# A change to a kernel

A Trainium2 kernel in raw Bass. Each change is traced through the code before it is run; then its result is given, and at the end why.

## The inputs

From the reference program:

~~~python
D_MODEL = 1024
BATCH = 1
SEQ = 256
DEPTH = 1
HEAD_DIM = 64
ATTN_HEADS = 8
ATTN_WIDTH = ATTN_HEADS * HEAD_DIM
ROPE_DIM = HEAD_DIM // 4
ROPE_THETA = 500000.0
DILATED_PATTERNS = ((128, 1), (512, 4), (2048, 16))
HG_HEADS = 4
HG_EXPAND = 128
HG_VDIM = 128
HG_KDIM = HG_HEADS * HG_EXPAND
HG_WIDTH = HG_HEADS * HG_VDIM
HG_CHUNK = 64
MIX_WIDTH = ATTN_WIDTH + HG_WIDTH
IN_SIZES = (ATTN_WIDTH, ATTN_WIDTH, ATTN_WIDTH, HG_KDIM, HG_KDIM, HG_WIDTH, HG_WIDTH)
IN_COLS = sum(IN_SIZES)
D_FF = 2816
EPS = 1e-6
NEG_INF = -1e30
DEPTH_2 = 2
CHUNK = 64
D_A = D_MODEL // 2
S5_H = 16
S5_G = D_A // S5_H
S5_P = 64
DT_MIN = 1e-3
DT_MAX = 1e-1
D_B = D_MODEL - D_A
POOL_WINDOWS = (2, 4, 8, 16)
POOL_GROUPS = len(POOL_WINDOWS)
POOL_C = D_B // POOL_GROUPS
SB_HEADS = 16
SB_HEAD_DIM = D_MODEL // SB_HEADS
SB_BLOCK = 128
N_EXPERTS = 16
N_EXPERT_GROUPS = 4
EXPERTS_PER_GROUP = N_EXPERTS // N_EXPERT_GROUPS
TOP_K = 2
D_EXPERT = 512
PLE_DIM = 256
LN_EPS = 1e-5
F32 = jnp.float32
def setup_inputs(seed=0):
    out = dict(first_inputs(seed))
    for name, value in second_inputs(seed + 1).items():
        if name != "x":
            out[name + "_2"] = value
    return out
def setup_inputs(seed=0):
    import zlib
    import numpy as np
    out = dict(_drawn_inputs(seed))
    spreads = {}
    factors = {'q_norm': 3.985,
     'k_norm': 4.227,
     's5_lambda_re_2': 64.0,
     's5_b_re_2': 3.438,
     'ffn2_norm': 3.438,
     's5_b_im_2': 6.584,
     's5_c_re_2': 2.778,
     's5_c_im_2': 3.234,
     'ln_ffn_g_2': 2.814,
     'ln_ffn_b_2': 2.954}
    for name, (base, spread) in spreads.items():
        noise = np.random.default_rng([zlib.crc32(name.encode()), seed]).standard_normal(out[name].shape)
        drawn = base * np.exp(spread * noise) if base else spread * noise
        out[name] = jnp.asarray(drawn.astype(out[name].dtype))
    for name, factor in factors.items():
        out[name] = (out[name] * factor).astype(out[name].dtype)
    return out
~~~

## The kernel

This version passes the check below. Parts that the changes do not touch are left out, as marked.

~~~python
from contextlib import ExitStack, nullcontext
import math
import numpy as np
import concourse.bass as bass
from concourse import mybir
from concourse.alu_op_type import AluOpType as ALU
F32 = mybir.dt.float32
I32 = mybir.dt.int32
F32R = mybir.dt.float32r
ACT = mybir.ActivationFunctionType
AX = mybir.AxisListType.X
T = 256
D = 1024
ALPHA = 4 ** 0.25
CAP = 64
RING = 8
SPLIT = 4
EXTRA = 6
SCOLS = 2048
GROUPS = 11
# ... lines 21 to 27 stand in the diff
    at, out = 0, {}
    for name, n in table:
        out[name] = (at, n)
        at += n
    return out, at
class Line:
    def __init__(self, sem):
        self.sem, self.n = sem, 0
class Signal:
# ... lines 37 to 44 left out
    def mark(self, *key, by=1):
        self.line.n += by
        self.value[key] = self.line.n
        return self.line.sem, by
    def at(self, *key):
        return self.line.sem, self.value.get(key, 1)
    def now(self):
        return self.line.sem, self.line.n
# ... lines 53 to 63 left out
def build(nc, a):
    ctx = ExitStack()
    with ctx:
        base = -(-nc.sbuf_base // 512) * 512
        mem = [0]
        def place(name, at, cols, dt=F32):
            return nc.alloc_sbuf_tensor_at(name, [128, cols], dt, offset=base + 4 * at)[:, :]
        def sb(name, cols, dt=F32):
            at = mem[0]
            mem[0] += -(-cols // 16) * 16
            return place(name, at, cols, dt)
        ring = sb("ring", (RING + SPLIT) * SCOLS)
        halves = place("halves", mem[0] - (RING + SPLIT) * SCOLS, (RING + SPLIT) * SCOLS, F32R)
        xs_at = mem[0]
        Xs = sb("Xs", 2048)
        XN = sb("XN", 2048)
        XNr = place("XNr", mem[0] - 2048, 2048, F32R)
# ... lines 81 to 91 left out
        rest = -(-mem[0] // 128) * 128
        rest_cols = (nc.sbuf_usable_end - base) // 4 - rest
        FB = 9728
        HS, HF = place("HS", rest + FB, 1024), place("HF", rest + FB + 1024, 1024)
        HTh, HTl = place("HTh", rest + FB + 2048, 1024, F32R), place("HTl", rest + FB + 3072, 1024, F32R)
        TMP = place("TMP", rest + FB + 4096, 2048)
        n_phase = [0]
        def phase(start=0):
            n_phase[0] += 1
            at, tag = [start], f"p{n_phase[0]}_"
            def carve(cols, dt=F32):
                at[0] += cols
                assert at[0] <= rest_cols, (at, rest_cols)
                return place(f"{tag}{at[0]}", rest + at[0] - cols, cols, dt)
            carve.at = at
            return carve
        banks = [ctx.enter_context(nc.psum_tensor(f"pb{i}", [128, 512], F32)) for i in range(8)]
# ... lines 109 to 114 left out
        def signal(name, on=None):
            return Signal(on or line(name))
        def par(name, lo=0, n=None):
            o, w = po[name]
            return PR[:, o + lo:o + lo + (w - lo if n is None else n)]
# ... lines 120 to 123 left out
        X3 = Xs[:, :].rearrange("p (t d) -> p t d", t=2)
        XN3 = XN[:, :].rearrange("p (t d) -> p t d", t=2)
        XT3 = [x.rearrange("p (k t) -> p k t", k=8) for x in (XTh, XTl)]
        small_at = [0]
        def small(n):
            at = small_at[0]
            small_at[0] += n
            assert small_at[0] <= 704
            return SM[:, at:at + n]
# ... lines 133 to 140 left out
        plan, index, whole = [], {}, set()
# ... lines 142 to 225 left out
        def act_split(e, c, upto):
            for n in range(c.split, min(upto + 1, len(plan))):
                if n not in whole:
                    e.wait_ge(land[home[n]], landed[n])
                    if high_gone[n] >= 0:
                        e.wait_ge(*used.at(high_gone[n]))
                    e.copy(split_of(n)[0], raw_of(n)).then_inc(*high.mark(n))
                c.split = n + 1
        def dve_split(e, c, upto):
            for n in range(c.split, min(upto + 1, len(plan))):
                if n not in whole:
                    h, l = split_of(n)
                    e.wait_ge(*high.at(n))
                    e.tensor_tensor(l, raw_of(n), h.bitcast(F32), ALU.subtract).then_inc(*low.mark(n))
                c.split = n + 1
# ... lines 241 to 266 left out
        turned, xt_high, xt_low, x_new = signal("turned"), signal("xt_high"), signal("xt_low"), signal("x_new")
        def dve_rms(e, c, key, add):
            for t in range(2):
# ... lines 270 to 273 left out
                e.wait_ge(*c.chain.now())
                e.tensor_scalar(r, ss[:, t:t + 1], 1.0 / D, 1e-6, ALU.mult, ALU.add).then_inc(*mean_sq.mark(key, t))
            for t in range(2):
                r = rs[:, t:t + 1]
                e.wait_ge(*root.at(key, t))
                e.reciprocal(r, r).then_inc(*c.chain.mark())
                e.wait_ge(*c.chain.now())
                e.tensor_scalar(XN3[:, t, :], X3[:, t, :], r, None, ALU.mult).then_inc(*xn.mark(key, t))
        def act_root(e, key):
            for t in range(2):
                r = rs[:, t:t + 1]
                e.wait_ge(*mean_sq.at(key, t))
                e.activation(r, r, ACT.Sqrt).then_inc(*root.mark(key, t))
        def pe_turn(e, key, src3, ready, between=None):
            for t in range(2):
                if t and between:
                    between()
                e.wait_ge(*ready(t))
                for kp in range(4):
                    for k in range(2):
                        i = e.transpose(banks[4 + kp][:, k * 256 + t * 128:k * 256 + t * 128 + 128],
                                        src3[:, t, (2 * kp + k) * 128:(2 * kp + k + 1) * 128], ident)
                    if t:
                        i.then_inc(*turned.mark(key, kp))
        def act_xt(e, key, weight):
            for kp in range(4):
                P = banks[4 + kp]
                e.wait_ge(*turned.at(key, kp))
                if weight is None:
                    e.copy(XTh[:, kp * 512:kp * 512 + 512], P[:, :]).then_inc(*xt_high.mark(key, kp, 0))
                else:
                    for k in range(2):
                        i = 2 * kp + k
                        e.activation(XT3[0][:, i, :], P[:, k * 256:k * 256 + 256], ACT.Copy,
                                     scale=weight[:, i:i + 1]).then_inc(*xt_high.mark(key, kp, k))
        def dve_xt(e, key, weight):
            for kp in range(4):
                P = banks[4 + kp]
                if weight is None:
                    f = slice(kp * 512, kp * 512 + 512)
                    e.wait_ge(*xt_high.at(key, kp, 0))
                    e.tensor_tensor(XTl[:, f], P[:, :], XTh[:, f].bitcast(F32), ALU.subtract).then_inc(*xt_low.mark(key, kp))
                else:
                    e.wait_ge(*xt_high.at(key, kp, 1))
                    for k in range(2):
                        i = 2 * kp + k
                        r = e.scalar_tensor_tensor(XT3[1][:, i, :], P[:, k * 256:k * 256 + 256], weight[:, i:i + 1],
                                                   XT3[0][:, i, :].bitcast(F32), ALU.mult, ALU.subtract)
                    r.then_inc(*xt_low.mark(key, kp))
        acc_half = signal("acc_half")
        def dve_add(e, key, t, ready, scale_x, scale_acc, first=0):
# ... lines 325 to 332 left out
            e.wait_ge(*x_new.now())
# ... lines 334 to 346 left out
        def pe_ffn(e, f):
            def up(n):
# ... lines 349 to 352 left out
                for half in range(2):
                    for k in range(8):
                        if n == 0 and half == 0 and k % 2 == 0:
                            e.wait_ge(*xt_low.at(f.key, k // 2))
# ... lines 357 to 395 left out
        def dve_ffn(e, c, f, aside):
            for g in range(f.groups):
                if g in aside:
                    aside[g]()
                for n in (2 * g, 2 * g + 1):
# ... lines 401 to 405 left out
                    e.tensor_tensor(f.hT[1][:, n % f.slots, :], hf, f.hT[0][:, n % f.slots, :].bitcast(F32),
                                    ALU.subtract).then_inc(*f.h_low.mark(f.key, n))
# ... lines 408 to 426 left out
        def pe_proj(e, key, rhs3, P, fresh=None):
            blk, W = weights(e, key, k=8)
            for c in range(2):
                for k in range(8):
                    if fresh and c == 0 and k % 2 == 0:
                        e.wait_ge(*xt_low.at(fresh, k // 2))
# ... lines 433 to 436 left out
        def pe_tok(e, name, b0, b1, fresh=None, between=None):
            for half in range(2):
                blk, W = weights(e, (name, half), k=4)
                for t, b in ((0, b0), (1, b1)):
                    for k in range(4):
                        if fresh and t == 0 and k % 2 == 0:
                            e.wait_ge(*xt_low.at(fresh, 2 * half + k // 2))
# ... lines 444 to 460 left out
        def act_constants(e):
            e.wait_ge(l_par, 16)
            e.copy(rwh[:, 0:128], par("rw"))
            e.activation(rwh[:, 128:240], par("rw", 0, 112), ACT.Copy, scale=0.0).then_inc(*rw_high.mark())
# ... lines 465 to 469 left out
        def dve_constants(e, c):
            e.wait_ge(*rw_high.at())
            e.tensor_tensor(rwl[:, 0:128], par("rw"), rwh[:, 0:128].bitcast(F32), ALU.subtract)
            e.tensor_scalar(rwl[:, 128:240], par("rw", 0, 112), 0.0, None, ALU.mult).then_inc(*rw_low.mark())
            e.tensor_tensor(lm, lbv[:, 0, :], lbv[:, 1, :], ALU.max).then_inc(*c.chain.mark())
            e.wait_ge(*c.chain.now())
            e.tensor_tensor(l0, lbv[:, 0, :], lm, ALU.subtract)
            e.tensor_tensor(l1, lbv[:, 1, :], lm, ALU.subtract).then_inc(*lb_sub.mark())
            e.wait_ge(*lb_exp.at())
            e.tensor_tensor(l1, l0, l1, ALU.add).then_inc(*c.chain.mark())
            e.wait_ge(*c.chain.now())
            e.reciprocal(l1, l1).then_inc(*c.chain.mark())
            e.wait_ge(*c.chain.now())
            e.tensor_tensor(lbs, l0, l1, ALU.mult).then_inc(*c.chain.mark())
            e.wait_ge(*c.chain.now())
# ... lines 485 to 674 left out
        def act_mix(e, c):
# ... lines 676 to 684 left out
            e.activation(E2, G, ACT.Exp, scale=-1.0).then_inc(*g_exp.mark("E2"))
# ... lines 686 to 690 left out
            for i in range(2):
                for half in range(2):
                    act_split(e, c, index[("w_tok", i), half] + SPLIT - 1 + (half == 0))
                for t in range(2):
# ... lines 695 to 698 left out
                    e.activation(hs3[i][:, t, :], hs3[i][:, t, :], ACT.Sqrt).then_inc(*qk_root.mark(i, t))
# ... lines 700 to 703 left out
            def turned_qk(i, scale):
                for gp in range(2):
                    e.wait_ge(*qk_turned.at(i, gp))
                    e.activation(qkT[i][:, gp * 512:gp * 512 + 512], turned_bank(i, gp)[:, :], ACT.Copy,
                                 scale=scale).then_inc(*qkt_kept.mark(i, gp))
# ... lines 709 to 720 left out
            def values(hp):
                e.wait_ge(*att_v.at(2 * hp + 1))
                e.copy(XT3[0][:, hp, :], banks[6 + hp % 2][:, 0:256]).then_inc(*mix_high.mark("pv", hp))
# ... lines 724 to 733 left out
            def roots():
                e.wait_ge(*rec_mean.at())
                e.activation(rss, rss, ACT.Sqrt).then_inc(*rec_root.mark())
            def rec_xt():
                for hp in range(2):
                    e.wait_ge(*rec_turned.at(hp))
                    e.activation(XTh[:, (4 + 2 * hp) * 256:(6 + 2 * hp) * 256], banks[1 - hp][:, :], ACT.Copy,
                                 scale=par("hgn")).then_inc(*mix_high.mark("rec", hp))
# ... lines 742 to 774 left out
        def dve_mix(e, c):
            for g in range(2):
                dve_split(e, c, index["w_hf", g] + SPLIT)
            e.wait_ge(*lb_done.now())
# ... lines 779 to 789 left out
            e.wait_ge(*scan_done.now())
            e.tensor_tensor(Gt16, gl.to_broadcast([128, 16, 64]), G16, ALU.subtract).then_inc(*g_left.mark())
# ... lines 792 to 800 left out
            for i in range(2):
                for half in range(2):
                    dve_split(e, c, index[("w_tok", i), half] + SPLIT - 1 + (half == 0))
                for t in range(2):
                    e.wait_ge(*qk_sq.at(i, t))
                    e.tensor_reduce(hs3[i][:, t, :], q4[i][:, t, :, :], AX, ALU.add).then_inc(*c.chain.mark())
                    e.wait_ge(*c.chain.now())
# ... lines 808 to 810 left out
                    e.reciprocal(hs3[i][:, t, :], hs3[i][:, t, :]).then_inc(*c.chain.mark())
                    e.wait_ge(*c.chain.now())
# ... lines 813 to 824 left out
            def scaled(h):
                p = PB[h % NP]
                e.wait_ge(*att_exp.at(h))
                e.reciprocal(aden[:, 2 * h:2 * h + 2], aden[:, 2 * h:2 * h + 2]).then_inc(*c.chain.mark())
                e.wait_ge(*c.chain.now())
# ... lines 830 to 832 left out
            def values(hp):
                e.wait_ge(*mix_high.at("pv", hp))
                e.tensor_tensor(XT3[1][:, hp, :], banks[6 + hp % 2][:, 0:256], XT3[0][:, hp, :].bitcast(F32),
                                ALU.subtract).then_inc(*mix_low.mark("pv", hp))
# ... lines 837 to 842 left out
            def states(n):
# ... lines 844 to 847 left out
                else:
                    e.wait_ge(*state_n.now())
# ... lines 850 to 856 left out
            def gated():
                e.wait_ge(*rec_root.at())
                e.reciprocal(rss, rss).then_inc(*c.chain.mark())
                e.wait_ge(*c.chain.now())
# ... lines 861 to 866 left out
            def rec_xt():
                for hp in range(2):
                    f = slice((4 + 2 * hp) * 256, (6 + 2 * hp) * 256)
                    e.wait_ge(*mix_high.at("rec", hp))
                    e.scalar_tensor_tensor(XTl[:, f], banks[1 - hp][:, :], par("hgn"), XTh[:, f].bitcast(F32), ALU.mult,
                                           ALU.subtract).then_inc(*mix_low.mark("rec", hp))
# ... lines 873 to 901 left out
        def pool_mix(e, c):
# ... lines 903 to 905 left out
            for i in range(2):
                for t in range(2):
# ... lines 908 to 911 left out
                    e.wait_ge(*c.chain.now())
# ... lines 913 to 920 left out
                    e.wait_ge(*c.chain.now())
                    e.tensor_tensor(x1, R[0], R[1], ALU.subtract)
                    e.tensor_tensor(x2, R[2], R[3], ALU.add).then_inc(*roped.mark(i, t))
                    e.wait_ge(*roped.now())
# ... lines 925 to 942 left out
        def act_tables(e, c):
            e.activation(dt_, par("ldt"), ACT.Exp).then_inc(*s5_dt.mark())
# ... lines 945 to 948 left out
            e.activation(sh, rr, ACT.Sin, scale=0.5).then_inc(*s5_sin.mark())
        def dve_tables(e, c):
            lre, lim = par("lre"), par("lim")
            def then(i):
                i.then_inc(*c.chain.mark())
                e.wait_ge(*c.chain.now())
# ... lines 955 to 965 left out
            e.wait_ge(*s5_cos.now())
# ... lines 967 to 983 left out
        def act_lam(e, step):
# ... lines 985 to 987 left out
            else:
# ... lines 989 to 991 left out
                e.activation(lk_dt, lk_im, ACT.Sin, scale=0.5).then_inc(*k_sin.mark())
        def dve_lam(e, c, step):
            def then(i):
                i.then_inc(*c.chain.mark())
                e.wait_ge(*c.chain.now())
# ... lines 997 to 1011 left out
        def pool_tables(e, c):
            A, B, C, E = (TMP[:, 512 * i:512 * i + 512] for i in range(4))
            def then(i):
                i.then_inc(*c.chain.mark())
                e.wait_ge(*c.chain.now())
# ... lines 1017 to 1187 left out
        def act_ssm(e, c):
# ... lines 1189 to 1206 left out
            for g in range(4):
                if g % 2 == 0:
                    e.wait_ge(*(used.at(index["pool_w"]) if g else pool_mixed.at()))
                e.activation(XT3[0][:, 4 + g, :], banks[g // 2][:, g % 2 * 256:g % 2 * 256 + 256], ACT.Copy,
                             scale=par("ps", g, 1)).then_inc(*pool_high.mark(g))
            e.wait_ge(*rotated.at("all"))
            for q in range(4):
                e.wait_ge(*y_done.at(q))
                e.activation(yg3[:, q, :], y_bank(q), ACT.Gelu_apprx_tanh).then_inc(*y_gelu.mark(q))
                e.wait_ge(*y_gelu.now())
# ... lines 1217 to 1229 left out
        def dve_ssm(e, c):
            def then(i):
                i.then_inc(*c.chain.mark())
                e.wait_ge(*c.chain.now())
            def unit(a_):
# ... lines 1235 to 1242 left out
                e.wait_ge(*rotated.now())
# ... lines 1244 to 1247 left out
                e.wait_ge(*decayed.now())
# ... lines 1249 to 1252 left out
                e.tensor_tensor(s, RP[:, 0:256], RP[:, 256:512], ALU.subtract).then_inc(*state_re.mark(a_))
# ... lines 1254 to 1261 left out
            e.wait_ge(*recent_dve.now())
            e.wait_ge(*recent_act.at(1))
            for q in range(4):
                i = e.scalar_tensor_tensor(KL[:, 0, q, :], ident, par("sd", q, 1), KL[:, 0, q, :], ALU.mult, ALU.add)
            i.then_inc(*recent_dve.mark("skip"))
            unit(1)
            dve_split(e, c, index["pool_w"])
            unit(2)
            for gp in range(2):
                f = slice(gp * 512, gp * 512 + 512)
                e.wait_ge(*win_high.at(gp))
                e.tensor_tensor(yl[:, f], banks[2 + gp][:, :], yh[:, f].bitcast(F32), ALU.subtract).then_inc(*win_low.mark(gp))
            unit(3)
            e.wait_ge(*state_re.now())
            e.wait_ge(*state_im.at(3))
            e.tensor_copy(RW[:, 0:1], RW[:, 0:1]).then_inc(*rotated.mark("all"))
            for g in range(4):
                P = banks[g // 2]
                e.wait_ge(*pool_high.at(g | 1))
                e.scalar_tensor_tensor(XT3[1][:, 4 + g, :], P[:, g % 2 * 256:g % 2 * 256 + 256], par("ps", g, 1),
                                       XT3[0][:, 4 + g, :].bitcast(F32), ALU.mult, ALU.subtract).then_inc(*pool_low.mark(g))
            dve_split(e, c, index["w_glu"])
            for q in range(4):
                e.wait_ge(*y_high.at(q))
                e.tensor_tensor(ygs[1][:, q, :], yg3[:, q, :], ygs[0][:, q, :].bitcast(F32), ALU.subtract).then_inc(*y_low.mark(q))
            dve_split(e, c, index["ab_out", 2])
            for mp in range(2):
# ... lines 1289 to 1292 left out
                e.tensor_tensor(XTl[:, f], sg[:, f], XTh[:, f].bitcast(F32), ALU.subtract).then_inc(*cat_low.mark(mp))
            for n in (index["w_glu"], index["ab_out", 2]):
                dve_split(e, c, n + SPLIT - 1)
        def pool_ssm(e, c):
            e.wait_ge(*used.at(ffns[1].last))
            e.memset(KL, 0.0).then_inc(*recent_zero.mark())
            for a_ in range(4):
# ... lines 1300 to 1304 left out
                e.wait_ge(*c.chain.now())
                e.tensor_tensor(ST[:, a_, 1, :, :], RQ[:, 0:256], RQ[:, 256:512], ALU.add).then_inc(*state_im.mark(a_))
        GB = XN
        bst, mv, rstd = small(24), small(4), small(2)
        st4 = bst.rearrange("p (t h s) -> p t h s", t=2, h=2)
        mv2 = mv.rearrange("p (t s) -> p t s", t=2)
        l_g, l_b = sem("l_g"), sem("l_b")
        variance, deviation = signal("variance"), signal("deviation")
        moe_half, moe_end = ([sem(f"moe_{x}{i}") for i in range(2)] for x in ("half", "end"))
        def act_norm_load(e, i):
            e.dma_start(GB[:, 0:1024], a["ln_g"][i].partition_broadcast(128)).then_inc(l_g, 16)
            e.dma_start(GB[:, 1024:2048], a["ln_b"][i].partition_broadcast(128)).then_inc(l_b, 16)
        def act_norm(e, i, beside=None):
            for t in range(2):
                r = rstd[:, t:t + 1]
                e.wait_ge(*variance.at(i, t))
                e.activation(r, r, ACT.Sqrt).then_inc(*deviation.mark(i, t))
                if t == 0 and beside:
                    beside()
        def dve_norm(e, c, i, add):
            def then(s):
                s.then_inc(*c.chain.mark())
                e.wait_ge(*c.chain.now())
            for t in range(2):
                x, r, m = X3[:, t, :], rstd[:, t:t + 1], mv2[:, t, :]
                src = [X3[:, t, h * 512:h * 512 + 512] for h in range(2)]
                if add:
                    add(t)
                    for h in range(2):
                        s = e.bn_stats(st4[:, t, h, :], src[h])
                else:
                    src = [banks[2 * t + h][:, :] for h in range(2)]
                    if t == 0:
# ... lines 1338 to 1344 stand in the diff
                e.tensor_scalar(r, m[:, 1:2], 1e-5, None, ALU.add).then_inc(*variance.mark(i, t))
                if t == 0:
                    e.wait_ge(l_g, 16 * (i + 1))
                if add:
                    e.scalar_tensor_tensor(x, x, m[:, 0:1], GB[:, 0:1024], ALU.subtract, ALU.mult)
                else:
                    for h in range(2):
                        f = slice(h * 512, h * 512 + 512)
                        e.scalar_tensor_tensor(x[:, f], src[h], m[:, 0:1], GB[:, f], ALU.subtract, ALU.mult)
                e.wait_ge(*deviation.at(i, t))
                then(e.reciprocal(r, r))
                if t == 0:
# ... lines 1357 to 1362 stand in the diff
            for t in range(2):
                mm(e, banks[2 * t + h][:, :], ident, X3[:, t, h * 512:h * 512 + 512], True, False)
        carve = phase()
        SV = carve(2048)
        sqT, skT = [carve(512) for _ in range(2)], [carve(512) for _ in range(2)]
# ... lines 1368 to 1407 left out
        def pe_stick(e):
            pe_tok(e, ("sb_v", 0), 4, 5, "stick")
            pe_tok(e, ("sb_v", 1), 6, 7)
            for g in range(4):
                if g:
                    e.wait_ge(*sb_kept.at(4 * g - 3))
                pe_proj(e, ("sb_q", g), XT3, banks[0])
                pe_proj(e, ("sb_k", g), XT3, banks[1])
# ... lines 1416 to 1440 left out
        def act_stick(e, c):
# ... lines 1442 to 1449 left out
            for v in range(2):
                for half in range(2):
                    act_split(e, c, index[("sb_v", v), half] + SPLIT - 1 + (half == 0))
                for t in range(2):
                    tok_done(e, ("sb_v", v), t)
                    e.copy(SV3[:, t, v * 512:v * 512 + 512], banks[4 + 2 * v + t][:, :]).then_inc(*sv_kept.mark(v, t))
            act_split(e, c, index[("sb_v", 1), 1] + SPLIT)
            for g in range(4):
# ... lines 1458 to 1463 stand in the diff
                    e.wait_ge(*sb_kept.at(h))
                    if h >= 8:
                        e.wait_ge(*sb_sum.at(h - 8))
                    e.activation(LL[h % 8], ZS[h % 12], ACT.Abs).then_inc(*c.chain.mark("abs", h))
                for h in range(4 * g, 4 * g + 4):
                    e.wait_ge(*c.chain.at("abs", h))
                    e.activation(LL[h % 8], LL[h % 8], ACT.Exp, scale=-1.0).then_inc(*sb_exp.mark(h))
                if g >= 1:
                    weigh(g - 1)
                for h in range(4 * g, 4 * g + 4):
                    e.wait_ge(*sb_exp.at(h))
                    e.activation(LL[h % 8], LL[h % 8], ACT.Ln, bias=1.0).then_inc(*sb_log.mark(h))
            values(2)
            weigh(3)
            for g in range(2):
                act_split(e, c, index["sb_out", g] + SPLIT)
            values(3)
            act_split(e, c, index["sb_out", 2] + SPLIT)
        def dve_stick(e, c):
            def values(g):
                for hp in (2 * g, 2 * g + 1):
                    e.wait_ge(*o_high.at(hp))
                    e.tensor_tensor(OT3[1][:, hp, :], values_bank(hp)[:, 0:256], OT3[0][:, hp, :].bitcast(F32),
                                    ALU.subtract).then_inc(*o_low.mark(hp))
            def after(g):
                for h in range(4 * g, 4 * g + 4):
                    z = ZS[h % 12]
                    e.wait_ge(*sb_sum.at(h))
                    e.tensor_tensor(z, z, banks[4 + h % 4][:, 0:384], ALU.subtract).then_inc(*sb_after.mark(h))
            dve_split(e, c, index[("sb_v", 1), 1] + SPLIT)
            for g in range(4):
# ... lines 1495 to 1505 left out
                dve_split(e, c, index["sb_k", g] + SPLIT)
# ... lines 1507 to 1512 left out
            for g in range(2):
                dve_split(e, c, index["sb_out", g] + SPLIT)
# ... lines 1515 to 1528 left out
        sco, sel, rank, mask, gat = (small(32) for _ in range(5))
        gsc, grk = small(8), small(8)
        slot_gate = small(8)
        wsum = small(2)
        lower = con("lower").rearrange("p (i j) -> p i j", i=4)
        places_m, ple = place("places", rest + 2048, 2048, F32R), place("ple", rest + 4096, 2048)
        cmp1, cmp2 = place("cmp1", rest + 6144, 128), place("cmp2", rest + 6272, 128)
        XL = place("x_low", rest + 6400, 2048, F32R)
# ... lines 1537 to 1539 left out
        XG = [place(f"gather{i}", at, 2048) for i, at in enumerate((rest + 8448, rest))]
        gate_parts = place("gate_parts", rest + 15616, 64, F32R).rearrange("p (t n) -> p t n", t=2)
        LGT = place("logits_t", rest + 2048, 256)
# ... lines 1543 to 1567 left out
        def pe_router(e, i):
            e.wait_ge(*rw_low.at())
            e.wait_ge(*ple_kept.at(i))
            for k in range(8):
                if k % 2 == 0:
                    e.wait_ge(*xt_low.at(("moe", i), k // 2))
# ... lines 1574 to 1587 left out
        def dve_router(e, c, i):
            def then(j):
                j.then_inc(*c.chain.mark())
                e.wait_ge(*c.chain.now())
# ... lines 1592 to 1609 left out
            then(e.tensor_tensor(sel3, sc3, par("rb").unsqueeze(1).to_broadcast([128, 2, 16]), ALU.add))
# ... lines 1611 to 1631 left out
        def dve_places(e, c, i):
            def then(j):
                j.then_inc(*c.chain.mark())
                e.wait_ge(*c.chain.now())
# ... lines 1636 to 1689 left out
        def dve_before_moe(e, c, i):
# ... lines 1691 to 1696 left out
            e.wait_ge(*c.chain.now())
            e.tensor_tensor(gate_parts[:, :, 16:32], g3, gate_parts[:, :, 0:16].bitcast(F32),
                            ALU.subtract).then_inc(*gates_parted.mark(i))
            e.wait_ge(*x_copied.at(i))
            e.tensor_tensor(XL, Xs, XNr.bitcast(F32), ALU.subtract).then_inc(*x_low.mark(i))
# ... lines 1702 to 1704 left out
            for b in (0, 1, 3, 2):
# ... lines 1706 to 1709 left out
                e.wait_ge(*ple_mul.now())
# ... lines 1711 to 1716 left out
            e.wait_ge(*c.chain.now())
# ... lines 1718 to 1721 left out
        SG3 = place("spreads", rest + 4096, 2048, F32R).rearrange("p (x t) -> p x t", x=8)
        SL = [place(f"slots_silu{i}", pr_at + po["bre"][0] + 256 * i, 256) for i in range(2)]
        HM = [place(f"slots_h{i}", pr_at + po["bim"][0] + 256 * i, 256) for i in range(2)]
        HT4 = [place(f"slots_ht{i}", rest + 10496 + 512 * i, 512).rearrange("p (c n) -> p c n", c=4) for i in range(2)]
        Y = [[place(f"slots_y{h}{y}", xs_at + 1024 * h + 512 * y, 512, F32R) for y in range(2)] for h in range(2)]
        XG3 = both(XG, lambda x: x.rearrange("p (k n) -> p k n", k=8))
        class Slots:
            def __init__(self, i):
# ... lines 1730 to 1732 left out
                self.turned, self.spread = signal("turned", pe), signal("spread", pe)
# ... lines 1734 to 1742 left out
        def pe_slots(e, s):
# ... lines 1744 to 1761 left out
            def turn(p, n):
# ... lines 1763 to 1769 left out
                j.then_inc(*s.turned.mark(p, n))
# ... lines 1771 to 1790 left out
                        j = mm(e, D[r, :], HT4[p % 2][:, c, r], blk[x][1][:, c, :], c == 0, c == 3)
                        if c == 3:
                            j.then_inc(*used.mark(blk[x][0]))
            def spread(p, h):
                e.wait_ge(*s.y_low.at(p, h))
                for t in range(2):
# ... lines 1797 to 1804 stand in the diff
                e.wait_ge(*ident_done.at())
                e.wait_ge(*ple_added.at(i, 2))
                for q in range(4):
                    if q == 1:
                        e.wait_ge(*gate_kept.at(i))
                    for k in range(2):
# ... lines 1811 to 1850 left out
        def act_slots(e, c, s):
# ... lines 1852 to 1857 left out
            def kept(p, n):
                e.wait_ge(*s.turned.at(p, n))
                e.copy(HT4[p % 2][:, 2 * n:2 * n + 2, :], banks[7][:, 0:256]).then_inc(*s.h_kept.mark(p, n))
            def high(p, h):
# ... lines 1862 to 1866 left out
                e.activation(Y[h][0], down_bank(p, h)[:, :], ACT.Copy, scale=slot_gate[:, p:p + 1]).then_inc(*s.y_high.mark(p, h))
# ... lines 1868 to 1870 left out
            for p in range(9):
# ... lines 1872 to 1880 left out
                if p == 6:
                    e.wait_ge(*s.gathered.at(3, 3))
                    act_norm_load(e, 2 * i + 1)
        def dve_slots(e, c, s):
            i = s.i
            def mul(p, n):
                e.wait_ge(*s.silu.at(p, n))
                if p:
                    e.wait_ge(*s.turned.at(p - 1, n))
# ... lines 1890 to 1893 left out
            def low(p, h):
                e.wait_ge(*s.y_high.at(p, h))
                e.scalar_tensor_tensor(Y[h][1], down_bank(p, h)[:, :], slot_gate[:, p:p + 1], Y[h][0].bitcast(F32), ALU.mult,
                                       ALU.subtract).then_inc(*s.y_low.mark(p, h))
# ... lines 1898 to 1908 left out
        GG, gT = place("dense_gates", rest + 6144, 4096), place("dense_gate_t", rest + 11264, 256)
        HTD = [[place(f"dense_ht{p}{x}", rest + 4096 * p + 1024 * x, 1024).rearrange("p (c t) -> p c t", c=4)
                for x in range(2)] for p in range(2)]
        SD = [place(f"dense_silu{x}", rest + 10240 + 512 * x, 512) for x in range(2)]
        XD = place("dense_x", rest + 2048, 2048)
        XD3 = XD.rearrange("p (k t) -> p k t", k=8)
        class Dense:
            def __init__(self, i):
                self.i, self.key = i, ("moe", i)
                pe, act, dve = line(f"d{i}_pe"), line(f"d{i}_act"), line(f"d{i}_dve")
                self.x_turned, self.turned, self.rows = signal("x_turned", pe), signal("turned", pe), signal("rows", pe)
# ... lines 1920 to 1922 left out
        def pe_dense(e, f):
# ... lines 1924 to 1961 left out
            j.then_inc(*f.turned.mark())
# ... lines 1963 to 1975 left out
            for p in range(9):
                for n in range(2):
                    if p < 8:
                        up(p, n)
                    if p >= 1:
# ... lines 1981 to 1987 stand in the diff
            e.wait_ge(*ple_added.at(f.i, 2))
            for ep in range(8):
                e.wait_ge(*f.rows.at(ep))
                e.copy(GG[:, 512 * ep:512 * ep + 512], banks[4 + (ep + 1) % 4][:, :]).then_inc(*f.gates.mark(ep))
            for p in range(8):
# ... lines 1993 to 2001 left out
        def dve_dense(e, c, f):
            e.wait_ge(*f.turned.at())
# ... lines 2004 to 2008 left out
            for p in range(8):
                for n in range(2):
# ... lines 2011 to 2014 left out
                    e.wait_ge(*f.mul.now())
# ... lines 2016 to 2026 left out
        def sp_program(e):
            for t in range(2):
                e.dma_start(X3[:, t, :], a["x"][:, t, :]).then_inc(l_x[t], 16)
            e.dma_start(CO[:, :], a["consts"]).then_inc(l_con, 16)
            sp_stream(e)
            for t in range(2):
                e.wait_ge(*x_new.at("norm", 3, t))
                e.dma_start(a["out"][:, t, :], X3[:, t, :]).then_inc(l_out, 16)
            e.wait_ge(l_out, 32)
        def pe_program(e, c):
            def idle(n, P=banks[7]):
                for _ in range(n):
                    mm(e, P[:, :], ident, CO[:, 0:512], True, True)
            e.wait_ge(l_con, 16)
            pe_turn(e, "ffn1", XN3, lambda t: xn.at("ffn1", t))
            idle(2, banks[3])
            pe_ffn(e, ffns[0])
            idle(3)
            e.wait_ge(*mean_sq.at("mix", 1))
            idle(2)
            pe_turn(e, "mix", XN3, lambda t: xn.at("mix", t))
            pe_mix(e)
            idle(3)
            e.wait_ge(*mean_sq.at("ffn2", 1))
            idle(2)
            pe_turn(e, "ffn2", XN3, lambda t: xn.at("ffn2", t))
            pe_ffn(e, ffns[1])
            pe_turn(e, "ssm", X3, lambda t: x_new.at("ffn2", t))
# ... lines 2055 to 2061 stand in the diff
                e.wait_ge(*ple_kept.at(i))
                idle(2, banks[3])
                pe_before_moe(e, i)
                short, n = choose(e, i), used.n
                with e.If(short):
                    pe_slots(e, slots[i])
# ... lines 2068 to 2071 left out
        def act_program(e, c):
            act_root(e, "ffn1")
            act_split(e, c, 0)
            e.wait_ge(l_par, 16)
            act_xt(e, "ffn1", par("n1"))
            act_split(e, c, SPLIT - 1)
            act_ffn(e, c, ffns[0], {1: lambda: (act_constants(e), act_tables(e, c))})
            act_root(e, "mix")
            act_split(e, c, ffns[0].last + SPLIT)
            act_xt(e, "mix", par("nm"))
# ... lines 2082 to 2084 left out
            act_split(e, c, index["w_out", 3] + SPLIT)
            act_xt(e, "ffn2", par("n2"))
            e.dma_start(XN[:, 0:1536], a["s5k"]).then_inc(l_k, 16)
            act_ffn(e, c, ffns[1], {1: lambda: act_lam(e, 0), 3: lambda: act_lam(e, 1)})
            act_split(e, c, ffns[1].last + SPLIT)
            e.dma_start(b_lanes, a["s5b"].rearrange("p (c j h) -> p c j h", c=2, j=16)).then_inc(l_sb, 16)
            e.dma_start(PM, a["windows"].rearrange("p (g c t) -> p g c t", g=4, c=2)).then_inc(l_pm, 16)
            act_xt(e, "ssm", None)
# ... lines 2093 to 2100 stand in the diff
                act_split(e, c, index[("ple_gate", i), 0])
                act_xt(e, ("moe", i), None)
                act_before_moe(e, c, i)
                short = choose(e, i)
                with e.If(short):
# ... lines 2106 to 2112 stand in the diff
            dve_rms(e, c, "ffn1", lambda t: e.wait_ge(l_x[t], 16))
            dve_split(e, c, 0)
            dve_xt(e, "ffn1", par("n1"))
            dve_split(e, c, SPLIT - 1)
            dve_ffn(e, c, ffns[0], {1: lambda: (dve_constants(e, c), dve_tables(e, c))})
            dve_rms(e, c, "mix", add("ffn1", "ffn1", ffns[0].last, None, 0.5))
            dve_xt(e, "mix", par("nm"))
            dve_split(e, c, ffns[0].last + SPLIT)
            dve_mix(e, c)
            dve_rms(e, c, "ffn2", add("mix", "w_out", index["w_out", 3], None, 1.0, 2))
            dve_xt(e, "ffn2", par("n2"))
            dve_split(e, c, index["w_out", 3] + SPLIT)
            dve_ffn(e, c, ffns[1], {2: lambda: dve_lam(e, c, 0), 4: lambda: dve_lam(e, c, 1)})
            for t in range(2):
                dve_add(e, "ffn2", t, acc_done("ffn2", ffns[1].last, t), None, 0.5)
            dve_xt(e, "ssm", None)
            dve_split(e, c, ffns[1].last + SPLIT)
# ... lines 2130 to 2136 stand in the diff
                dve_split(e, c, index[("ple_gate", i), 0])
                dve_xt(e, ("moe", i), None)
                dve_before_moe(e, c, i)
                short = choose(e, i)
                with e.If(short):
# ... lines 2142 to 2154 stand in the diff
            for s in lines:
                s.n = 0
            sp(lambda e: sp_program(e))
            pe(lambda e: pe_program(e, Program(chains["pe"])))
            act(lambda e: act_program(e, Program(chains["act"])))
# ... lines 2160 to 2165 left out
def _constants():
# ... lines 2167 to 2174 left out
    def bias(dist):
        n = ((dist >= 0) & (dist <= 128)).astype(int) + ((dist >= 0) & (dist % 4 == 0)) + ((dist >= 0) & (dist % 16 == 0))
        return np.where(n > 0, np.log(np.maximum(n, 1)), -1e30).astype(f)
    c["nbias"] = -np.concatenate([bias(i - j), bias(128 + i - j), bias(i - j)], axis=1)
# ... lines 2179 to 2182 left out
    c["cos"] = np.cos(ang).astype(f).reshape(2, 128, 8).transpose(1, 0, 2).reshape(128, 16)
    c["sin"] = np.sin(ang).astype(f).reshape(2, 128, 8).transpose(1, 0, 2).reshape(128, 16)
    w = np.array([2, 4, 8, 16])[:, None]
    behind = 128 + np.arange(16)[None, None, :] - np.arange(128)[:, None, None]
    c["pcross"] = ((behind < w[None]) / w[None]).astype(f).reshape(128, 64)
    k = np.arange(4)
    c["lower"] = np.broadcast_to((k[None, :] < k[:, None]).astype(f).reshape(1, 16), (128, 16))
    c["iota"] = np.broadcast_to(np.arange(64, dtype=f), (128, 64))
    return np.concatenate([np.asarray(c[n], f).reshape(128, w_) for n, w_ in CONSTS], axis=1)
def _windows():
# ... lines 2193 to 2195 left out
    return (near / count - (t == s)).astype(np.float32).reshape(128, 1024)
def _layout(inp):
    x = {k: np.asarray(v) for k, v in inp.items()}
    def colpart(v, k):
        return v.reshape(k, 128).T
    def cols(w, n):
        K, N = w.shape
        return w.reshape(K // 128, 128, N // n, n).transpose(2, 1, 0, 3).reshape(N // n, 128, K // 128 * n)
    def rows(w, k):
        K, N = w.shape
        return w.reshape(K // 128 // k, k, 128, N).transpose(0, 2, 1, 3).reshape(K // 128 // k, 128, k * N)
    def ffn(w1, w3):
        n = w1.shape[1] // 128
        return np.stack([cols(w, 128).reshape(n, 128, 8, 128) for w in (w1, w3)], axis=3).reshape(n, 128, 2048)
    o = {}
    p = {"n1": colpart(x["ffn1_norm"], 8), "nm": colpart(x["mix_norm"], 8), "n2": colpart(x["ffn2_norm"], 8),
         "lb": x["hg_lb_logits"].reshape(2, 4, 128).transpose(2, 0, 1).reshape(128, 8),
         "hgn": x["hg_out_norm"].reshape(128, 1),
         "qn": np.broadcast_to(x["q_norm"].reshape(1, 64), (128, 64)),
         "kn": np.broadcast_to(x["k_norm"].reshape(1, 64), (128, 64)),
         "lre": x["s5_lambda_re_2"].reshape(16, 128).T, "lim": x["s5_lambda_im_2"].reshape(16, 128).T,
# ... lines 2217 to 2223 stand in the diff
        for g in range(2):
            z[:, g, :, :, g, :] = b[:, :, g].transpose(1, 3, 0, 2)
        p[n] = z.reshape(128, 512)
    o["params"] = np.concatenate([p[n].reshape(128, w) for n, w in PARAMS], axis=1)
    cc = []
    for key in ("s5_c_re_2", "s5_c_im_2"):
        c = x[key].reshape(16, 2, 16, 64)
# ... lines 2231 to 2233 left out
        cc.append(z.reshape(128, 512))
    o["s5c"] = np.concatenate(cc, axis=1)
    bb = []
    for key in ("s5_b_re_2", "s5_b_im_2"):
        b = x[key].reshape(16, 2, 64, 16)
# ... lines 2239 to 2241 left out
        bb.append(z.reshape(128, 512))
    o["s5b"] = np.concatenate(bb, axis=1)
    lam = []
    for v in (x["s5_lambda_re_2"], x["s5_lambda_im_2"], np.repeat(x["s5_log_dt_2"].reshape(16, 2), 64, axis=1)):
        v = v.reshape(4, 4, 1, 128).transpose(1, 2, 0, 3)
        lam.append(np.broadcast_to(v, (4, 32, 4, 128)).reshape(128, 512))
    o["s5k"] = np.concatenate(lam, axis=1)
    o["consts"] = _constants()
    o["x"] = x["x"].reshape(2, 128, 1024).transpose(1, 0, 2)
# ... lines 2251 to 2260 left out
    o["pool_w"] = x["pool_w_2"][0].transpose(1, 0, 2).reshape(128, 512)
# ... lines 2262 to 2265 left out
    o["sb_v"] = np.stack([rows(w[:, s:s + 512], 4) for s in (2048, 2560)])
    o["sb_out"] = rows(x["sb_w_out_2"][0], 2)
    o["ln_g"] = np.stack([x["ln_mix_g_2"], x["ln_ffn_g_2"]], axis=1).reshape(4, 1024)
    o["ln_b"] = np.stack([x["ln_mix_b_2"], x["ln_ffn_b_2"]], axis=1).reshape(4, 1024)
    o["p"] = x["p_2"].reshape(2, 256, 2, 128).transpose(0, 3, 2, 1).reshape(2, 128, 512)
    o["ple_proj"] = np.stack([rows(x["ple_w_proj_2"][i], 2) for i in range(2)])
    o["ple_gate"] = np.stack([rows(x["ple_w_gate_2"][i], 2) for i in range(2)])
    w = np.stack([x["moe_w1_2"], x["moe_w3_2"]]).reshape(2, 2, 16, 2, 4, 128, 2, 256)
    o["moe_w13"] = w.transpose(1, 2, 6, 3, 5, 4, 0, 7).reshape(2, 16, 2, 2, 128, 2048)
    w = x["moe_w2_2"].reshape(2, 16, 4, 128, 2, 512)
    o["moe_w2"] = w.transpose(0, 1, 4, 3, 2, 5).reshape(2, 16, 2, 128, 2048)
    return {k: np.ascontiguousarray(v) for k, v in o.items()}
def kernel(**inputs):
# ... lines 2279 to 2288 left out
    return r.results[0]["out_0"].reshape(1, 256, 1024)
~~~

## The check

Each version is built for the chip and then run in the instruction-level simulator with its race detector on. The run must end, and the outputs must be finite and agree with the reference within bounds. A version can fail by a data race, a semaphore race, a deadlock, NaN or inf, wrong values, a read of memory that it has not written, or a refusal by the build. The simulator fills memory that was never written with NaN and refuses most reads of bytes that still belong to an earlier tile. The race detector takes semaphore waits and drains, with what follows from them, as order. Queue order serves between TensorE's matmuls and transposes, except in the row-tile case below; on another engine it does not order a compute instruction's write after an earlier compute instruction's read, whatever the distance. It also counts as data races, when nothing orders them, two engines on one PSUM bank and 32-partition quadrant, reads included; two matmuls from different row tiles of one tiling mode into one bank and quadrant; and two Pool instructions in which different Q7 cores both read or both write the same 16 partitions, the cores being counted from each operand's start partition. A wait on an engine's compute instruction covers its earlier compute instructions. Most reads of SBUF or PSUM bytes last written under another tensor's name are refused, padding included.

## Change 1, to the kernel above

~~~diff
--- before.py
+++ after.py
@@ -21,7 +21,7 @@
 TWO_PI = 2 * math.pi
 MAGIC = 1.5 * 2.0 ** 23
 PARAMS = [("bre", 512), ("bim", 512), ("n1", 8), ("nm", 8), ("n2", 8), ("lb", 8), ("hgn", 1), ("qn", 64), ("kn", 64), ("lre", 16),
-          ("lim", 16), ("ldt", 16), ("sd", 4), ("ps", 4), ("rb", 16), ("rw", 128)]
+          ("lim", 16), ("ldt", 16), ("sd", 4), ("ps", 4), ("rb", 16), ("rw", 128), ("lg", 8), ("lt", 8)]
 CONSTS = [("ident", 128), ("ones", 128), ("tri", 128), ("strict", 128), ("neg", 128), ("nbias", 384),
           ("hgm", 128), ("seg", 256), ("cos", 16), ("sin", 16), ("pcross", 64), ("lower", 16), ("iota", 64)]
 def offsets(table):
@@ -1338,7 +1338,7 @@
                         e.wait_ge(moe_half[i // 2], 1)
                         for u in range(2):
                             e.bn_stats(st4[:, u, 0, :], banks[2 * u][:, :])
-                        e.wait_ge(moe_end[i // 2], 1)
+                        e.wait_ge(moe_end[i // 2], 2)
                     s = e.bn_stats(st4[:, t, 1, :], src[1])
                 then(s)
                 then(e.bn_aggr(m, st4[:, t, :, :]))
@@ -1357,6 +1357,62 @@
                     e.wait_ge(l_b, 16 * (i + 1))
                 e.scalar_tensor_tensor(x, x, r, GB[:, 1024:2048], ALU.mult, ALU.add).then_inc(*x_new.mark("norm", i, t))
             e.wait_ge(*x_new.now())
+        x_hat, shifted, affine_done = signal("x_hat"), signal("shifted"), signal("affine_done")
+        nm = small(2)
+        hat = [place(f"hat{i}", rest + 8192 + 256 * i, 256) for i in range(2)]
+        def dve_hat(e, c):
+            def then(s):
+                s.then_inc(*c.chain.mark())
+                e.wait_ge(*c.chain.now())
+            e.wait_ge(moe_half[0], 1)
+            for t in range(2):
+                e.bn_stats(st4[:, t, 0, :], banks[2 * t][:, :])
+            for t in range(2):
+                r, m = rstd[:, t:t + 1], mv2[:, t, :]
+                e.wait_ge(moe_end[0], t + 1)
+                then(e.bn_stats(st4[:, t, 1, :], banks[2 * t + 1][:, :]))
+                then(e.bn_aggr(m, st4[:, t, :, :]))
+                e.tensor_scalar(r, m[:, 1:2], 1e-5, None, ALU.add).then_inc(*variance.mark(1, t))
+                e.wait_ge(*deviation.at(1, t))
+                then(e.reciprocal(r, r))
+                e.tensor_scalar(nm[:, t:t + 1], m[:, 0:1], r, -1.0, ALU.mult, ALU.mult).then_inc(*shifted.mark(t))
+        def act_hat(e):
+            for t in range(2):
+                r = rstd[:, t:t + 1]
+                e.wait_ge(*variance.at(1, t))
+                e.activation(r, r, ACT.Sqrt).then_inc(*deviation.mark(1, t))
+                e.wait_ge(*shifted.at(t))
+                for h in range(2):
+                    e.activation(X3[:, t, h * 512:h * 512 + 512], banks[2 * t + h][:, :], ACT.Identity, bias=nm[:, t:t + 1],
+                                 scale=r).then_inc(*x_hat.mark(t, h))
+        def act_xt_affine(e):
+            g, b = par("lg"), par("lt")
+            for i in range(8):
+                P = banks[4 + i // 2][:, i % 2 * 256:i % 2 * 256 + 256]
+                e.wait_ge(*turned.at("stick", i // 2))
+                e.activation(XT3[0][:, i, :], P, ACT.Identity, bias=b[:, i:i + 1],
+                             scale=g[:, i:i + 1]).then_inc(*xt_high.mark("stick", i // 2, i % 2))
+        def dve_xt_affine(e, c):
+            g, b = par("lg"), par("lt")
+            for i in range(8):
+                P = banks[4 + i // 2][:, i % 2 * 256:i % 2 * 256 + 256]
+                y = hat[i % 2]
+                e.wait_ge(*turned.at("stick", i // 2))
+                e.wait_ge(*xt_high.at("stick", i // 2, 1))
+                e.tensor_scalar(y, P, g[:, i:i + 1], b[:, i:i + 1], ALU.mult, ALU.add).then_inc(*c.chain.mark())
+                e.wait_ge(*c.chain.now())
+                j = e.tensor_tensor(XT3[1][:, i, :], y, XT3[0][:, i, :].bitcast(F32), ALU.subtract)
+                if i % 2:
+                    j.then_inc(*xt_low.mark("stick", i // 2))
+        def pool_affine(e, c):
+            e.wait_ge(l_g, 32)
+            e.wait_ge(l_b, 32)
+            e.wait_ge(*turned.at("stick", 3))
+            for t in range(2):
+                x = X3[:, t, :]
+                e.tensor_tensor(x, x, GB[:, 0:1024], ALU.mult).then_inc(*c.chain.mark())
+                e.wait_ge(*c.chain.now())
+                e.tensor_tensor(x, x, GB[:, 1024:2048], ALU.add).then_inc(*affine_done.mark(t))
         def normed_x(i):
             return lambda t: x_new.at("norm", i, t)
         def pe_carry(e, h):
@@ -1458,6 +1514,9 @@
                 e.wait_ge(*used.at(index["sb_q", g]))
                 e.activation(sqT[g % 2], banks[0][:, :], ACT.Copy, scale=0.125).then_inc(*sq_kept.mark(g))
                 act_split(e, c, index["sb_k", g] + SPLIT)
+                if g == 2:
+                    e.wait_ge(*affine_done.at(1))
+                    act_norm_load(e, 2)
                 if g >= 2:
                     values(g - 2)
                 for h in range(4 * g, 4 * g + 4):
@@ -1797,8 +1856,11 @@
                     for y in range(2):
                         j = mm(e, banks[2 * t + h][:, :], SG3[:, p, t * 128:t * 128 + 128], Y[h][y], False,
                                p == 7 and y == 1)
+                    if p == 7 and h:
+                        j.then_inc(moe_end[i], 1)
                 if p == 7:
-                    j.then_inc((moe_half, moe_end)[h][i], 1)
+                    if h == 0:
+                        j.then_inc(moe_half[i], 1)
                 else:
                     j.then_inc(*s.spread.mark(p, h))
             def turn_places():
@@ -1981,7 +2043,7 @@
                         down(p - 1, n)
             e.wait_ge(*used.now())
             e.sem_inc(moe_half[i], 1)
-            e.sem_inc(moe_end[i], 1)
+            e.sem_inc(moe_end[i], 2)
         def act_dense(e, c, f):
             e.wait_ge(*f.x_turned.at())
             act_norm_load(e, 2 * f.i + 1)
@@ -2055,7 +2117,8 @@
             pe_ssm(e)
             for i in range(2):
                 if i:
-                    pe_turn(e, "stick", X3, normed_x(1), lambda: idle(2, banks[0]))
+                    idle(2, banks[7])
+                    pe_turn(e, "stick", X3, lambda t: x_hat.at(t, 1))
                     pe_stick(e)
                 pe_ple_proj(e, i)
                 pe_turn(e, ("moe", i), X3, normed_x(2 * i))
@@ -2093,8 +2156,8 @@
             act_ssm(e, c)
             for i in range(2):
                 if i:
-                    act_xt(e, "stick", None)
-                    act_norm_load(e, 2)
+                    act_xt_affine(e)
+                    act_split(e, c, index[("sb_v", 0), 1])
                     act_stick(e, c)
                 act_norm(e, 2 * i)
                 act_ple_proj(e, i)
@@ -2106,7 +2169,11 @@
                     act_slots(e, c, slots[i])
                 with e.Else():
                     act_dense(e, c, dense[i])
-                act_norm(e, 2 * i + 1, None if i else lambda: act_split(e, c, index[("sb_v", 0), 1]))
+                if i:
+                    act_norm(e, 3)
+                else:
+                    act_split(e, c, index[("sb_v", 0), 0])
+                    act_hat(e)
         def dve_program(e, c):
             def add(key, name, last, scale_x, scale_acc, first=0):
                 return lambda t: dve_add(e, key, t, acc_done(name, last, t), scale_x, scale_acc, first)
@@ -2130,7 +2197,8 @@
             dve_ssm(e, c)
             for i in range(2):
                 if i:
-                    dve_xt(e, "stick", None)
+                    dve_xt_affine(e, c)
+                    dve_split(e, c, index[("sb_v", 0), 1])
                     dve_stick(e, c)
                 key, name = ("stick", "sb_out") if i else ("ssm", "ab_out")
                 dve_norm(e, c, 2 * i, add(key, name, index[name, 3], ALPHA, None))
@@ -2142,13 +2210,16 @@
                     dve_slots(e, c, slots[i])
                 with e.Else():
                     dve_dense(e, c, dense[i])
-                dve_norm(e, c, 2 * i + 1, None)
-                if i == 0:
+                if i:
+                    dve_norm(e, c, 3, None)
+                else:
                     dve_split(e, c, index[("sb_v", 0), 0])
+                    dve_hat(e, c)
         def pool_program(e, c):
             pool_mix(e, c)
             pool_tables(e, c)
             pool_ssm(e, c)
+            pool_affine(e, c)
             pool_stick(e, c)
         chains = {name: signal(name + "_chain") for name in ("pe", "act", "dve", "pool")}
         def programs(sp, pe, act, dve, pool):
@@ -2217,7 +2288,8 @@
          "ldt": np.repeat(x["s5_log_dt_2"].reshape(16, 2), 64, axis=1).T,
          "sd": x["s5_d_2"].reshape(4, 128).T, "ps": x["pool_scale_2"].reshape(4, 128).T,
          "rb": np.broadcast_to(x["router_bias_2"].reshape(1, 16), (128, 16)),
-         "rw": x["router_w_2"].reshape(8, 128, 16).transpose(1, 0, 2).reshape(128, 128)}
+         "rw": x["router_w_2"].reshape(8, 128, 16).transpose(1, 0, 2).reshape(128, 128),
+         "lg": colpart(x["ln_ffn_g_2"][0], 8), "lt": colpart(x["ln_ffn_b_2"][0], 8)}
     for n, key in (("bre", "s5_b_re_2"), ("bim", "s5_b_im_2")):
         b = x[key].reshape(4, 4, 2, 64, 16)
         z = np.zeros((4, 2, 16, 4, 2, 64), b.dtype)
~~~

### Trace

1. The hunks, in order.
- PARAMS gains `("lg", 8), ("lt", 8)` at the end, so PR gets 16 columns.
- `dve_norm`: the wait on `moe_end` goes from 1 to 2.
- New: `nm`, `hat`, signals `x_hat`, `shifted`, `affine_done`, and `dve_hat`, `act_hat`, `act_xt_affine`, `dve_xt_affine`, `pool_affine`. They touch banks 0 to 7, Xs, XTh, XTl, GB.
- `act_stick`: at g == 2 a wait on `affine_done`, then `act_norm_load(e, 2)`.
- `pe_slots`: `moe_end` is incremented once per t.
- `pe_dense`: `sem_inc(moe_end[i], 2)`.
- PE: `idle` on bank 7, then the turn waits on `x_hat`.
- ACT, DVE and Pool programs: new calls, moved splits.
- Layout: `lg`, `lt`.

2. PARAMS. The old sum is 512+512+24+8+1+128+48+8+16+128 = 1385 columns, the new 1401. `sb` rounds to 16: 1392 becomes 1408, 64 bytes more per partition. `rest` rounds to 128 columns, so it moves by 0 or 512 bytes. Lines 81 to 91 are left out, so the total cannot be formed. SL and HM overlay only columns 0 to 1023 of PR ("bre", "bim"); `lg` starts at 1385, so its bytes stay under PR's name. `colpart(v, 8)` puts features 128i to 128i+127 in column i, the chunk that `XT3[0][:, i, :]` holds. `nm` adds 2 to a sum capped at 704, and three semaphores are added against the 256 on the core, of which some are reserved; both full counts are left out.

3. `moe_end`. In `spread(7, 1)` t=0 writes bank 1 and increments to 1; t=1 writes bank 3 and increments to 2. `spread(7, 0)` still increments `moe_half` once, after t=1. The dense path adds 1 and 2 after `e.wait_ge(*used.now())`. `dve_hat` waits 1 then 2; `dve_norm` for i=3 waits 2 on `moe_end[1]`. Every wait can be met, all increments coming from PE. The Trainium skill's TensorE page says matmuls complete in program order, so value 1 means that t=0 is done.

4. Banks 0 to 3. After `moe_half` DVE reads banks 0 and 2 while PE may write 1 and 3. After value 1 DVE reads bank 1 while PE may write bank 3. ACT reads banks 0 and 1 only after `shifted.at(0)`, past DVE's statistics on 0, 1 and 2; DVE may then read bank 3. ACT reads 2 and 3 after `shifted.at(1)`. No pair shares a bank at once.

5. Does ACT overwrite Y, which lies on Xs, while PE still reads it? Y[0] is columns 0 to 1023, Y[1] 1024 to 2047. x_hat for t=0 writes columns 0 to 1023, read last by `spread(7, 0)`, finished before `moe_half`. x_hat for t=1 writes Y[1]'s bytes after `moe_end` reaches 2. Both closed, and all 2048 columns are rewritten under Xs before the transposes, which wait `x_hat.at(t, 1)`.

6. Statistics chain. `variance` t=0, ACT Sqrt, `deviation`, reciprocal with a chain wait, then `nm = mean * r * -1` and `shifted`. ACT computes x*r + nm, the normalised value. For t=1 DVE needs nothing from ACT before `variance.mark(1, 1)`, so there is no cycle. `st4` half 0 was written without an increment; the chain wait on half 1's `bn_stats` covers it.

7. The split before `act_hat` now runs ahead of `moe_end`. It waits `land` and `used.at(high_gone[n])`; DVE's split waits `high.at(n)`. PE's remaining MoE work needs only ACT and DVE instructions issued earlier on those queues, so the order makes no cycle. How `high_gone` accounts for the MoE blocks is left out; the printed wait is the guard. sb_v half 1 now comes after the affine transposes on both engines, and PE's second half waits for it.

8. PE. Are `idle(2, banks[7])` writes ordered after readers of bank 7? In slots ACT's `kept` copies bank 7 into HT4, which PE's `down` consumes, and that precedes `spread(7, ...)`. In dense, lines 1924 to 1987 are mostly left out; the final down projections consume what is read from the up banks. The turn into banks 4 to 7 follows on PE itself.

9. `act_xt_affine` and `dve_xt_affine`. For i=0,1 (bank 4) DVE waits `xt_high.at("stick", 0, 1)`, so ACT has left bank 4 and may read bank 5. For i=7 the bank is 7, key 3. Two fp32 pointer scalars share a dtype, and P is the sole PSUM tensor input; legal on VectorE. `tensor_tensor` has both inputs in SBUF from partition 0.

10. Does `hat[0]` at i=2 overwrite what i=0's unmarked subtract still reads? Queue order does not order that. At i=1 the chain wait is on i=1's `tensor_scalar`, issued after i=0's subtract, so it covers the subtract. i=3 against i=1 is closed by i=2's wait in the same way, up to i=7.

11. `hat` bytes are rest+8192 to rest+8703, over XL, XG[0] and GG. Their PE reads end before `turned`; DVE and ACT accesses there fed work that PE awaited. Each `hat` is fully written before its read. PE's V matmuls wait `xt_low` for every kp, so later scores come after the last `hat` read.

12. `pool_affine`. It waits l_g and l_b at 32 (loads 0 and 1) and `turned.at("stick", 3)`, the last transpose, which covers all PE reads of Xs and, through x_hat, ACT's writes. The add waits for the multiply by the chain. Operands are SBUF, 128 partitions from 0, so Q7 cores keep to their own partitions. GB row 1 is `ln_ffn_g_2[0]`, the same vector as `lg`.

13. Can load 2 overwrite GB early? ACT waits `affine_done.at(1)`, Pool's last add, so both GB halves are read; that also puts the step from 32 to 48 after Pool's waits. Pool needs nothing from ACT's g=2, so no cycle. DVE's norm 2 waits 48. At g=2 the load always comes first.

14. Who orders `dve_add` for "stick", which reads Xs, after Pool? ACT waited `affine_done` at g=2; `values(2)` and `values(3)` come later on ACT, and DVE's `values` waits `o_high`. That follows from waits. The old `x_new.mark("norm", 1, t)` has no printed reader left, since `normed_x` is used for 0 and 2 only.

15. Weighing: no printed line yields a fault. The riskiest new access is ACT's write of Xs over Y while PE finishes the spread; the `moe_end` count per t, through `shifted`, closes it. Next is Pool's in-place update, closed by `turned` before it and `affine_done` after it. Unseen are the space, the semaphore count and `high_gone`. The forecast is a pass.

Verdict before the run: it passes the check (chance of passing: 77 in 100).

### Result

The version passed the check.

## Why change 1 passed

A near version failed with a data race:

~~~text
PsumBankConflict: PSUM bank conflict (core 0): DVE READ(pb4) and the earlier Activation READ(pb4) both use PSUM bank 4, partitions 0-31, and nothing orders them: the earlier instruction is Activation instruction #416 and engine DVE is only synchronized with Activation instructions through #415.
Prior Instruction I-12052 : ACT Activation wait:S[turned]>=21 out=[dt.float32r@XTh_54_set+256:[[2048, 128], [1, 256]]] in=[dt.float32@pb4_set+256:[[512, 128], [1, 256]], dt.float32@PR_56_set+1394:[[1401, 128], [1, 1]], dt.float32@PR_56_set+1386:[[1401, 128], [1, 1]], 0] func=ActivationFunctionType.Identity  update:S[xt_high]++1
[cut]
~~~

From that version to this one:

~~~diff
--- before.py
+++ after.py
@@ -1399,5 +1399,5 @@
                 y = hat[i % 2]
                 e.wait_ge(*turned.at("stick", i // 2))
-                e.wait_ge(*xt_high.at("stick", i // 2, i % 2))
+                e.wait_ge(*xt_high.at("stick", i // 2, 1))
                 e.tensor_scalar(y, P, g[:, i:i + 1], b[:, i:i + 1], ALU.mult, ALU.add).then_inc(*c.chain.mark())
                 e.wait_ge(*c.chain.now())
~~~

The place most easily broken is `dve_xt_affine`, where DVE reads the PSUM bank that ACT reads too. Chunks i = 2kp and 2kp+1 share `banks[4 + i // 2]`, and ACT marks `xt_high` once per chunk. Before reading either half, DVE must know that ACT has left the whole bank. `e.wait_ge(*xt_high.at("stick", i // 2, 1))` says so: it names ACT's second and last read of that bank.

The near version waited for `xt_high.at("stick", i // 2, i % 2)`. At i=0 that covers only ACT's first half, so DVE's `tensor_scalar` on bank 4 had no order against ACT's read of columns 256 to 511. The message names that pair: DVE's read of pb4, and Activation instruction #416, whose input is `pb4_set+256`, with DVE synchronized only through #415. Its bias and scale sit at PR columns 1394 and 1386, which are chunk 1 of `lt` and `lg`.

The deciding rule is one bank and quadrant for one engine at a time, reads included. The check states it, and the skill's PSUM page agrees: ScalarE-read with VectorE-read raised the collision on 20 of 20 executes, at disjoint columns too. The near version on a chip: not run.

The trace in hindsight. Step 9 decided it: it quotes the key `("stick", 0, 1)` for both chunks of bank 4, concludes that ACT "has left bank 4", and runs on to bank 7, the line the near version had wrong.

Step 2's 1385 and 1401 recount correctly, and the message's row length of 1401 confirms the latter. The last weighing ranked the Y overlay and the Pool update above this wait, though the near run broke here.

The pass settles, for the simulator, the space and semaphore doubts of step 2. It also settles the `high_gone` doubt of step 7 and the dense reads of step 8, as far as the run took that branch; all rested on left-out lines. Step 11's statement that earlier accesses of the `hat` bytes "fed work that PE awaited" was partly a guess too.

To carry over. When a change makes two engines read parts of one PSUM bank and quadrant chunk by chunk, check that the second engine waits for the first engine's last access to that bank and quadrant, not for the access to its own chunk.
